# A change to a kernel

A Trainium2 kernel in Tile. Each change is traced through the code before it is run; then its result is given, and at the end why.

## The inputs

From the reference program:

~~~python
D_MODEL = 1024
BATCH = 1
SEQ = 2048
DEPTH = 1
DEC_BATCH = 8
DEC_SEQ = 4
PAST_LEN = 2048
PAGE_SIZE = 128
ATT_HEAD_DIM = 64
ATT_HEADS = (D_MODEL // 2) // ATT_HEAD_DIM
ATT_KV_HEADS = ATT_HEADS // 4
ATT_GROUP = ATT_HEADS // ATT_KV_HEADS
ATT_WIDTH = ATT_HEADS * ATT_HEAD_DIM
WINDOW = 128
NUM_BUCKETS = 32
MAX_DISTANCE = 128
HG_KEY = 128
HG_VAL = 128
HG_HEADS = (D_MODEL // 2) // HG_VAL
HG_WIDTH = HG_HEADS * HG_VAL
HG_FDIM = HG_HEADS * HG_KEY
HG_CHUNK = 64
MIX_WIDTH = ATT_WIDTH + HG_WIDTH
D_FF = ((8 * D_MODEL // 3 + 127) // 128) * 128
CONV_W = 3
RMS_EPS = 1e-6
SPLITS = (ATT_WIDTH, ATT_KV_HEADS * ATT_HEAD_DIM, ATT_KV_HEADS * ATT_HEAD_DIM,
          HG_FDIM, HG_FDIM, HG_WIDTH, HG_WIDTH)
PROJ_WIDTH = sum(SPLITS)
SPLIT_IDX = [sum(SPLITS[:i + 1]) for i in range(len(SPLITS) - 1)]
kernel_name = 'hymba_swa_sink_hgrn2_convffn_step'
_first_inputs = setup_inputs
_narrow_inputs = setup_inputs
~~~

The reference program's inputs, by name, type and shape:

~~~text
x_prompt: float32 [1, 2048, 1024]
x_sample: float32 [8, 4, 1024]
cache_k_win: float32 [1, 8, 128, 2, 64]
cache_v_win: float32 [1, 8, 128, 2, 64]
state_hgrn: float32 [1, 8, 4, 128, 128]
state_conv: float32 [1, 8, 2, 2816]
norm1_g: float32 [1, 1024]
w_in: float32 [1, 1024, 2816]
attn_sinks: float32 [1, 8]
rel_bias: float32 [32, 8]
lb_gamma: float32 [2, 512]
attn_out_g: float32 [1, 512]
hg_out_g: float32 [1, 512]
w_out: float32 [1, 1024, 1024]
norm2_g: float32 [1, 1024]
w_ffn_in: float32 [1, 1024, 5632]
conv_w: float32 [1, 3, 2816]
conv_b: float32 [1, 2816]
w_ffn_out: float32 [1, 2816, 1024]
final_g: float32 [1024]
~~~

## The kernel

This version passes the check below. Parts that the changes do not touch are left out, as marked.

~~~python
from bisect import insort
from contextlib import ExitStack, contextmanager
import numpy as np
import concourse.bass as bass
import concourse.tile as tile
from concourse import mybir
from concourse._compat import with_exitstack
F32 = mybir.dt.float32
F32R = mybir.dt.float32r
I32 = mybir.dt.int32
U8 = mybir.dt.uint8
BF16 = mybir.dt.bfloat16
AF = mybir.ActivationFunctionType
ALU = mybir.AluOpType
AX = mybir.AxisListType
P = 128
NMASK = 5 * 64 + 128
SEQ = 2048
NS = 32
KT = 8
NH = 4
DFF = 2816
NFF = DFF // P
EPS = 1e-6
NEG = -1.0e30
LEVELS = (64, 32, 16, 8, 4)
GROUPS = (2,) * 9 + (4,)
A_ORDER = (6, 7, 8, 9, 10, 11, 12, 13, 0, 1, 2, 3, 4, 5, 14, 15, 16, 17, 18, 19, 20, 21)
MIX_ORDER = (4, 5, 0, 1, 2, 3, 6, 7)
F_ORDER = []
for _g in range(1, len(GROUPS)):
    F_ORDER += [("w_fi", 4 * _g, 1024), ("w_fi", 4 * _g + 1, 1024)]
    F_ORDER += [(f"w_fo{_g - 1}", _v, 512) for _v in range(4)]
    F_ORDER += [("w_fi", 4 * _g + 2 + _i, 1024) for _i in range(2 * GROUPS[_g] - 2)]
F_LAST = [(f"w_fo{len(GROUPS) - 1}", _v, 1024) for _v in range(4)]
XTRA = 544
TQ = [512, 512, 512, 544]
BLK = [[(0, 512)]] * 3 + [[(0, 272), (272, 272)]]
V_N1, V_N2, V_NF, V_AG, V_HG, V_LB, V_CW, V_CB, V_SK, V_SR = 0, 8, 16, 24, 28, 32, 40, 106, 128, 136
V_N = 137
C_ID, C_M1 = 0, 128
C_N = 144
ENG = {mybir.EngineType.PE, mybir.EngineType.DVE, mybir.EngineType.Activation}
@with_exitstack
def hybrid_step(ctx, tc, ins, outs):
    nc = tc.nc
    LOOK, STEP, WAHEAD = 8, 2, 4
    WINDOW, GAP, AHEAD, PEN, SWITCH = 2.0, 0.4, 0.0, 4.0, 1.0
    P_EVAC, P_W, P_SIDE, P_N, P_A, P_H, P_FIN, P_START = 1.0, 0.5, 0.5, 0.5, 0.0, 0.0, 0.0, 0.5
    RESERVE = {"xx": 4}
    NSC = 0
    NORM, MIX = 0, 2
    clk = {"pe": 0.0, "act": 0.0, "dve": 0.0, "pool": 0.0, "sp": 0.0, "link": 0.0}
    wrote, used = {}, {}
    psum = set()
    nc.scalar.preload_act_table_set("natural_log_exp_and_others")
    table = ["e"]
    HOP = {("act", "dve"): 0.14, ("dve", "act"): 0.13, ("pe", "act"): 0.2, ("pe", "dve"): 0.2,
           ("dve", "pe"): 0.26, ("act", "pe"): 0.28}
    tiles, tracked, live, room, left = {}, {}, {}, {}, {}
    class Tile:
        def __init__(self, tag):
            self.tag, self.started, self.freed, self.closed = tag, False, False, False
            self.pend, self.writers = [], 0
    class Lane:
        def __init__(self, prio, background=False, lasting=False):
            self.q, self.tiles, self.kept = [], [], set()
            self.prio, self.background, self.lasting = prio, background, lasting
    class Op:
        def __init__(self, eng, cost, outs, srcs, fn, kind):
            self.eng, self.cost, self.outs, self.srcs, self.fn, self.kind = eng, cost, outs, srcs, fn, kind
            self.lane, self.done = None, False
    lanes = []
    ctx_lane = [None]
    class Part:
        def __init__(self, ap, part):
            self.ap, self.shape, self.dtype, self.name = ap, ap.shape, ap.dtype, f"{ap.tensor.name}#{part}"
        def bitcast(self, dt):
            p = Part(self.ap.bitcast(dt), 0)
            p.name = self.name
            return p
    def plain(a):
        return a.ap if isinstance(a, Part) else a
    def names(*aps):
        return [a.name if isinstance(a, Part) else a.tensor.name for a in aps if isinstance(a, Part) or hasattr(a, "tensor")]
    def tile_of(n):
        if n not in tiles:
            tiles[n] = Tile(None)
        return tiles[n]
    def alloc(pool, shape, dt, tag, name, bufs):
        t = pool.tile(shape, dt, tag=tag, name=name, bufs=bufs)
        n = t.tensor.name
        tiles[n] = Tile(tag)
        tracked.setdefault(tag, {})[n] = tiles[n]
        live.setdefault(tag, 0)
        left.setdefault(tag, [(0.0, "pe")] * bufs)
        room[tag] = bufs
        if ctx_lane[0] is not None:
            ctx_lane[0].tiles.append(n)
        return t
    def free(n, t):
        t.freed = True
        if t.started:
            live[t.tag] -= 1
            insort(left[t.tag], max(wrote.get(n, (0.0, "pe")), used.get(n, (0.0, "pe"))))
        tracked[t.tag].pop(n, None)
    def close(*ts):
        for a in ts:
            n = a if isinstance(a, str) else a.tensor.name
            t = tiles[n]
            t.closed = True
            if not t.pend and not t.freed and t.tag is not None:
                free(n, t)
    def keep(*ts):
        ctx_lane[0].kept.update(names(*ts))
    def ready_at(op):
        t = 0.0
        for n in op.srcs:
            w = wrote.get(n)
            if w:
                t = max(t, w[0] + (HOP.get((w[1], op.eng), 0.2) if w[1] != op.eng else 0.0))
        for n in op.outs:
            for w in (wrote.get(n), used.get(n)):
                if w:
                    t = max(t, w[0] + (HOP.get((w[1], op.eng), 0.2) if w[1] != op.eng else 0.0))
            x = tiles[n]
            if not x.started and x.tag is not None and left[x.tag]:
                w = left[x.tag][0]
                t = max(t, w[0] + (HOP.get((w[1], op.eng), 0.2) if w[1] != op.eng else 0.0))
        return t
    def note(eng, cost, outs, srcs, t):
        if eng == "dma":
            clk["sp"] += 0.48
            clk["link"] += cost
            t = max(t + cost, clk["sp"] + cost, clk["link"]) + 1.9
            for n in outs:
                wrote[n] = (t, eng)
            for n in srcs:
                used[n] = (t, eng)
            return
        clk[eng] = t = t + cost
        for n in srcs:
            used[n] = (t, eng)
        for n in outs:
            wrote[n] = (t, eng)
    def issue(op):
        at = max(ready_at(op), clk.get(op.eng, clk["pe"]))
        for n in {*op.outs, *op.srcs}:
            t = tiles[n]
            if op.lane is not None:
                t.pend.remove(op)
                t.writers -= n in op.outs
            if t.tag is not None and not t.started:
                t.started = True
                live[t.tag] += 1
                left[t.tag].pop(0)
        if op.lane is not None:
            op.lane.q.remove(op)
            if not op.lane.q and not op.lane.lasting:
                lanes.remove(op.lane)
        cost = op.cost
        if op.kind is not None and op.kind != table[0]:
            if op.kind == "e":
                nc.scalar.preload_act_table_set("natural_log_exp_and_others")
            cost += 1.28
            table[0] = op.kind
        note(op.eng, cost, op.outs, op.srcs, at)
        op.fn()
        op.done = True
        for n in {*op.outs, *op.srcs}:
            t = tiles[n]
            if t.closed and not t.pend and not t.freed and t.tag is not None:
                free(n, t)
    def blockers(op):
        b = []
        for n in op.srcs:
            for p in tiles[n].pend:
                if p is op:
                    break
                if n in p.outs:
                    b.append(p)
        for n in op.outs:
            for p in tiles[n].pend:
                if p is op:
                    break
                b.append(p)
        return b
    def blocked(op):
        for n in op.srcs:
            for p in tiles[n].pend:
                if p is op or not tiles[n].writers:
                    break
                if n in p.outs:
                    return True
        for n in op.outs:
            q = tiles[n].pend
            if q and q[0] is not op:
                return True
        return False
    def safe(tag, name):
# ... lines 201 to 204 left out
        for n, t in tracked[tag].items():
# ... lines 206 to 208 left out
            if own.background:
                continue
            ends = t.closed and all(p.lane is own for p in t.pend)
            d = demand.setdefault(own, [])
            if not t.started and n != name:
                d.append((t.pend[0].seq, 1))
            if ends:
# ... lines 216 to 230 left out
    def fits(op):
        for n in (*op.outs, *op.srcs):
            t = tiles[n]
            if t.tag is not None and not t.started:
                if op.lane is not None and op.lane.background and room[t.tag] - live[t.tag] <= RESERVE.get(t.tag, 0):
                    return False
                if not safe(t.tag, n):
                    return False
        return True
    seq = [0]
    def submit(eng, cost, outs, srcs, fn, kind=None):
        op = Op(eng, cost, outs, srcs, fn, kind)
        for n in (*outs, *srcs):
            tile_of(n)
        if ctx_lane[0] is None:
            b = blockers(op)
            if b:
                work(lambda: all(p.done for p in b), {p.lane for p in b})
            work(lambda: fits(op))
            issue(op)
            return
        seq[0] += 1
        op.seq = seq[0]
        op.lane = ctx_lane[0]
        op.lane.q.append(op)
        for n in {*outs, *srcs}:
            tiles[n].pend.append(op)
            tiles[n].writers += n in outs
    def choose(now, wanted=None):
        best, pick = None, None
        for rank, lane in enumerate(lanes):
            for op in lane.q[:LOOK]:
                r = ready_at(op)
                c = clk.get(op.eng, now)
                start = max(r, c)
                if wanted is None:
                    if op.eng == "pe":
                        if r > now + AHEAD:
                            continue
                    elif op.eng != "dma" and (r > now + GAP or start > now + WINDOW):
                        continue
                key = start - lane.prio + 0.02 * rank
                if wanted is not None and lane in wanted:
                    key -= PEN
                if op.kind is not None and op.kind != table[0]:
                    key += SWITCH
                if (best is None or key < best) and not blocked(op) and fits(op):
                    best, pick = key, op
        return pick
    def poll():
        while True:
            op = choose(clk["pe"])
            if op is None:
                return
            issue(op)
    def work(done, wanted=()):
        while not done():
            op = choose(clk["pe"], wanted)
            if op is None:
                raise RuntimeError("no lane can go on: " + str({t: (live[t], room[t]) for t in live}))
            issue(op)
    @contextmanager
    def on(lane):
        old, ctx_lane[0] = ctx_lane[0], lane
        yield
        ctx_lane[0] = old
    def lay(gen, prio=0.0, background=False):
        lane = Lane(prio, background)
        with on(lane):
            for _ in gen:
                pass
        for n in lane.tiles:
            if n not in lane.kept:
                close(n)
        if lane.q:
            lanes.append(lane)
        return lane
    def drain(*ls):
        work(lambda: not any(x.q for x in ls), ls)
    evac = Lane(P_EVAC, lasting=True)
    wlane = Lane(P_W, True, True)
    side = Lane(P_SIDE, lasting=True)
    lanes += [evac, wlane, side]
    def width_of(a):
        return int(np.prod(a.shape[1:]))
    def act(out, in_, func, claim=None, **kw):
        kind = {AF.Exp: "e", AF.Ln: "e", AF.Sigmoid: "s", AF.Silu: "u"}.get(func)
        ptrs = names(kw.get("bias"), kw.get("scale"))
        submit("act", 0.093 * (1 + len(ptrs)) + width_of(out) / 1200, names(out, kw.get("accum_out"), claim),
               names(in_) + ptrs, lambda: nc.scalar.activation(plain(out), plain(in_), func, **kw), kind)
    class Vector:
        def __getattr__(self, op):
            def make(*args, **kw):
                out = kw.get("out", args[0] if args else None)
                srcs = names(*args[1:], *(v for k, v in kw.items() if k not in ("out", "accum_out")))
                rate = 960
                if op in ("tensor_copy", "tensor_scalar"):
                    src = kw.get("in0", args[1] if len(args) > 1 else None)
                    rate *= 1 if src.tensor.name in psum else 2
                ptrs = len(names(kw.get("scalar"), kw.get("scalar1"), kw.get("scalar2")))
                submit("dve", 0.068 + 0.061 * ptrs + width_of(out) / rate, names(out, kw.get("accum_out")), srcs,
                       lambda: getattr(nc.vector, op)(*map(plain, args), **{k: plain(v) for k, v in kw.items()}))
            return make
    dve = Vector()
    def fill(t, v):
        submit("pool", 0.1 + width_of(t) / 1200, names(t), [], lambda: nc.gpsimd.memset(t, v))
    def mm(out, lhsT, rhs, start, stop):
        n = width_of(out)
        m = width_of(lhsT)
        submit("pe", 0.003 + (n / 2400 if lhsT.dtype == F32R else max(m, n) / 600), names(out), names(lhsT, rhs),
               lambda: nc.tensor.matmul(plain(out), lhsT=plain(lhsT), rhs=plain(rhs), start=start, stop=stop))
    def tr(out, in_, identity):
        submit("pe", 0.107, names(out), names(in_, identity), lambda: nc.tensor.transpose(out, in_, identity))
    def dma(dst, src):
        submit("dma", int(np.prod(dst.shape)) * 4 / 330e3, names(dst), names(src), lambda: nc.sync.dma_start(dst, src))
    cst = ctx.enter_context(tc.tile_pool(name="cst", bufs=1))
    wp = ctx.enter_context(tc.tile_pool(name="wp", bufs=2))
    xp = ctx.enter_context(tc.tile_pool(name="xp", bufs=1))
    sp = ctx.enter_context(tc.tile_pool(name="sp", bufs=1))
    pg = ctx.enter_context(tc.tile_pool(name="pg", bufs=1, space=bass.MemoryType.PSUM))
    pm = ctx.enter_context(tc.tile_pool(name="pm", bufs=1, space=bass.MemoryType.PSUM))
    dp = ctx.enter_context(tc.tile_pool(name="dp", bufs=1, space=bass.MemoryType.DRAM))
    NX, NA, NB, NL = 50, 8, 7, 5
    NRAW, NPAIR = 2, 3
    def xx(shape, name, dt=F32):
        return alloc(xp, shape, dt, "xx", name, NX)
    def ta(shape, name, dt=F32):
        return alloc(xp, shape, dt, "ta", name, NA)
    def tb(shape, name, dt=F32):
        return alloc(xp, shape, dt, "tb", name, NB)
    def ld(shape, name, dt=F32):
        return alloc(xp, shape, dt, "ld", name, NL)
    def bank(pool, shape, tag, name, bufs):
        t = alloc(pool, shape, F32, tag, name, bufs)
        psum.update(names(t))
        return t
    def gbank(shape, name):
        return bank(pg, shape, "g", name, 2)
    def obank(shape, name):
        return bank(pm, shape, "o", name, 2)
    def mbank(shape, name):
        return bank(pm, shape, "m", name, 4)
    ctx.enter_context(tc.manual_schedule(engines=ENG))
    def small(shape, name, bufs=4):
        return alloc(sp, shape, F32, "s_" + name, name, bufs)
    def hilo(src, hi, lo):
        act(hi, src, AF.Copy)
        dve.tensor_tensor(out=lo, in0=src, in1=hi.bitcast(F32), op=ALU.subtract)
    order = []
    for half in range(2):
        for q in (2 * half, 2 * half + 1):
            order += [("w_in", u, 1024) for u in A_ORDER]
        first = [("w_fi", u, 1024) for u in range(4)]
        order += [("w_out", u, 1024) for u in range(KT)] * 2 + first * 2
        order += F_ORDER + F_LAST * (half == 0)
    wtiles = {}
    wnext = {"load": 0, "take": 0, "done": 0}
    def prefetch(upto):
        while wnext["load"] < min(upto, len(order)):
            i = wnext["load"]
            name, u, n = order[i]
            with on(wlane):
                raw = alloc(wp, [P, 1024], F32, "raw", f"wr{i}", NRAW)
                hi, lo = (alloc(wp, [P, 1024], F32R, "hl", f"w{c}{i}", 2 * NPAIR) for c in "hl")
                dma(raw[:, :n], ins[name][u])
                act(hi[:, :n], raw[:, :n], AF.Copy, claim=lo)
                dve.tensor_tensor(out=lo[:, :n], in0=raw[:, :n], in1=hi[:, :n].bitcast(F32), op=ALU.subtract)
            close(raw)
            wtiles[i] = (hi, lo)
            wnext["load"] += 1
    def take(name, u, width):
        i = wnext["take"]
        assert order[i][:2] == (name, u), (order[i], name, u)
        prefetch(i + WAHEAD)
        wnext["take"] += 1
        n = order[i][2]
        return tuple(t[:, :n].rearrange("p (k f) -> p k f", f=width) for t in wtiles[i])
    def done():
        while wnext["done"] < wnext["take"]:
            close(*wtiles.pop(wnext["done"]))
            wnext["done"] += 1
    def gemm(out, terms):
        n = 3 * len(terms)
        i = 0
        for wh, wl, xh, xl in terms:
            for a, b in ((wh, xh), (wh, xl), (wl, xh)):
                mm(out, lhsT=a, rhs=b, start=(i == 0), stop=(i == n - 1))
                i += 1
                if i % STEP == 0:
                    poll()
    def tick():
        prefetch(wnext["take"] + WAHEAD)
        poll()
    PARTS = [(0, 128), (128, 128), (256, 256)]
    xraw = []
    vec = cst.tile([P, V_N], F32, tag="vec", name="vec")
    for o, n in PARTS:
        kk = 512 // n
        ts = []
        for k in range(0, KT, kk):
            t = xx([P, kk, n], f"xr0_{o}_{k}_")
            dma(t, ins["x0"][:, k:k + kk, o:o + n])
            ts.append(t)
        xraw.append(ts)
        if o == 0:
            dma(vec, ins["vec"])
            prefetch(2)
            for op in [op for op in wlane.q if op.eng == "dma"]:
                issue(op)
    con = cst.tile([P, C_N], F32, tag="con", name="con")
    dma(con, ins["con"])
    ident = con[:, C_ID:C_ID + P]
    reset = cst.tile([P, XTRA], BF16, tag="reset", name="reset")
    fill(reset, 1.0)
    fill(reset[:, 0:512:P], 0.0)
    fill(reset[:, 512:XTRA:4], 0.0)
    ones = cst.tile([P, P], F32, tag="ones", name="ones")
    fill(ones, 1.0)
    epsc = cst.tile([P, 1], F32, tag="epsc", name="epsc")
    fill(epsc, EPS)
    def rms_rstd(acc, q, dim, name, pcs=None):
        r = tb([P, TQ[q]], f"rs_{name}")
        for o, n in (BLK[q] if pcs is None else pcs):
            ps = mbank([P, n], f"ss_{name}")
            mm(ps, lhsT=ones, rhs=acc[:, o:o + n], start=True, stop=True)
            act(r[:, o:o + n], ps, AF.Ln, scale=1.0 / dim, bias=epsc)
            act(r[:, o:o + n], r[:, o:o + n], AF.Exp, scale=-0.5)
        return r
    def add_square(acc, x, name):
        t = (xx if acc is None and name not in ("an", "n1 ") else tb)([P, x.shape[1]], f"sq_{name.strip()}")
        act(t, x, AF.Square)
        if acc is None:
            return t
        dve.tensor_tensor(out=acc, in0=acc, in1=t, op=ALU.add)
        close(t)
        return acc
    accs = {}
    def squares(q, key, get, n, name=None):
        acc = None
        for k in range(n):
            acc = add_square(acc, get(k), name or key)
        keep(acc)
        accs[key, q] = acc
        yield
    def norm_hilo(q, key, get, n, goff, dim, dst, inplace=False):
        acc = accs.pop((key, q))
        r = rms_rstd(acc, q, dim, f"{key}{q}")
        close(acc)
        yield
        for k in range(n):
            x = get(k)
            h = x if inplace else tb([P, TQ[q]], f"h_{key}{q}")
            dve.scalar_tensor_tensor(out=h, in0=x, scalar=vec[:, goff + k:goff + k + 1], in1=r,
                                     op0=ALU.mult, op1=ALU.mult)
            hi, lo = (xx([P, TQ[q]], f"{c}_{key}{q}_{k}_", F32R) for c in ("hi", "lo"))
            keep(hi, lo)
            hilo(h, hi, lo)
            dst[0].append(hi)
            dst[1].append(lo)
    xn = {}
    def load_x(q, k, alloc=ld):
        t = alloc([P, TQ[q]], f"xr{q}_{k}_")
        dma(t, ins[f"x{q}"][:, k, :])
        return t
    def norm1_sum(q):
        return squares(q, "n1", lambda k: load_x(q, k), KT, name="n1 " if q == 2 else "n1")
    def norm1(q):
        xn[q] = ([], [])
        return norm_hilo(q, "n1", lambda k: load_x(q, k), KT, V_N1, 1024, xn[q], inplace=True)
    def norm1_parts():
        xn[0] = tuple([xx([P, TQ[0]], f"{c}_n10_{k}_", F32R) for k in range(KT)] for c in ("hi", "lo"))
        keep(*xn[0][0], *xn[0][1])
        for i, (o, n) in enumerate(PARTS):
            kk = 512 // n
            sq = [tb([P, kk, n], "sq_n1") for _ in xraw[i]]
            for j, (s, t) in enumerate(zip(sq, xraw[i])):
                if j % 2 == 0:
                    act(s, t, AF.Square)
# ... lines 509 to 512 left out
            ps = mbank([P, n], "ss_n10")
            m = kk * len(sq)
            for k in range(m):
                mm(ps, lhsT=ones, rhs=sq[k // kk][:, k % kk, :], start=(k == 0), stop=(k == m - 1))
            r = tb([P, n], "rs_n10")
            act(r, ps, AF.Ln, scale=1.0 / 1024, bias=epsc)
            act(r, r, AF.Exp, scale=-0.5)
            for k in range(KT):
                h = tb([P, n], "h_n10")
                dve.scalar_tensor_tensor(out=h, in0=xraw[i][k // kk][:, k % kk, :], scalar=vec[:, V_N1 + k:V_N1 + k + 1], in1=r,
                                         op0=ALU.mult, op1=ALU.mult)
                hi, lo = (Part(xs[k][:, o:o + n], i) for xs in xn[0])
                act(hi, h, AF.Copy)
                dve.tensor_tensor(out=lo, in0=h, in1=hi.bitcast(F32), op=ALU.subtract)
            close(*xraw[i])
            yield
    lay(norm1_parts(), P_START)
    lmask = cst.tile([P, NMASK], U8, tag="lmask", name="lmask")
    lmf = xx([P, NMASK], "lmf")
    dma(lmf, ins["lmask"])
    with on(side):
        act(lmask, lmf, AF.Copy)
    close(lmf)
    one_b = xx([32, 392], "one_b")
    dma(one_b, ins["one_b"])
    msk_b = xx([8, 384], "msk_b")
    dma(msk_b, ins["msk_b"])
    anti = xx([P, P], "anti")
    dma(anti, ins["anti"])
    scr = dp.tile([8, 384], F32, tag="scr", name="scr")
    bias = []
    def build_bias():
# ... lines 545 to 557 left out
        for h2 in range(4):
# ... lines 559 to 561 left out
            bt = cst.tile([P, 2, 256], F32, tag=f"bias{h2}", name=f"bias{h2}")
# ... lines 563 to 565 left out
    def bias_sample():
        bias_s = xx([P, 2, 160], "bias_s")
        sel = [ld([4, 4, P], "sel") for _ in range(2)]
        for z in range(2):
            dma(sel[z], ins["sel"][:, 4 * z:4 * z + 4, :])
        sps = mbank([P, 132], "sps")
        for h in range(8):
            mm(sps, lhsT=sel[h // 4][:, h % 4, :], rhs=bias[h // 2][0:4, h % 2, 0:132],
                             start=(h == 0), stop=(h == 7))
        for z in range(2):
            act(bias_s[:, z, 0:P], sps[:, 0:P], AF.Copy)
        bnew = xx([P, 4], "bnew")
        dve.tensor_copy(bnew, sps[:, P:132])
# ... lines 579 to 588 left out
    lbt = cst.tile([P, 3, NH], F32, tag="lbt", name="lbt")
# ... lines 590 to 593 left out
    with on(side):
        dve.tensor_tensor(out=lm, in0=g0, in1=g1, op=ALU.max)
        dve.tensor_tensor(out=e0, in0=g0, in1=lm, op=ALU.subtract)
        dve.tensor_tensor(out=e1, in0=g1, in1=lm, op=ALU.subtract)
        act(e0, e0, AF.Exp)
        act(e1, e1, AF.Exp)
# ... lines 600 to 603 left out
        dve.tensor_scalar(out=lbt[:, 1, :], in0=lm, scalar1=-1.0, scalar2=1.0, op0=ALU.mult, op1=ALU.add)
        dve.tensor_scalar(out=lbt[:, 2, :], in0=lm, scalar1=1.0, scalar2=None, op0=ALU.subtract)
    close(lm, e0, e1)
    ctail = cst.tile([P, NFF, 2], F32, tag="ctail", name="ctail")
# ... lines 608 to 613 left out
    gates = {}
    def prod(q, name, u, w, src, pname):
        xh, xl = src
        for o, n in BLK[q]:
            ps = gbank([P, n], pname)
            gemm(ps, [(w[0][:, k, :], w[1][:, k, :], xh[k][:, o:o + n], xl[k][:, o:o + n]) for k in range(KT)])
            with on(evac):
                yield o, n, ps
            close(ps)
    def att_proj(q):
        T = TQ[q]
        st = {}
        st["k"] = kh, kl = xx([P, T], f"kh{q}", F32R), xx([P, T], f"kl{q}", F32R)
        vt = st["vt"] = xx([P, T], f"vt{q}")
        st["kraw"] = alloc(sp, [P, P + NS], F32, "kraw", "kraw", 1) if q == 3 else None
        for u in range(6):
            if u == 2:
                qo = st["qo"] = alloc(xp, [P, 4, T], F32, "qo", f"qo{q}", 1)
            w = take("w_in", u, P)
            for o, n, ps in prod(q, "w_in", u, w, xn[q], "ga"):
                if u == 0:
                    hi, lo = kh[:, o:o + n], kl[:, o:o + n]
                    act(hi, ps, AF.Copy)
                    dve.tensor_tensor(out=lo, in0=ps, in1=hi.bitcast(F32), op=ALU.subtract)
                    if q == 3 and o > 0:
                        dve.tensor_copy(st["kraw"], ps[:, n - NS - P:n])
                elif u == 1:
                    act(vt[:, o:o + n], ps, AF.Copy)
                else:
                    act(qo[:, u - 2, o:o + n], ps, AF.Copy, scale=0.125)
# ... lines 644 to 650 left out
    def attention(q, st):
        (kh, kl), vt, qo = st["k"], st["vt"], st["qo"]
        kj = kprev[0]
        vp = []
        def pad_v(src):
            vtp = mbank([P, P], "vtp")
            tr(vtp, src, ident)
            v = xx([P, 8, 64], "vpad", F32R)
            fill(v.bitcast(F32), 0.0)
            src = vtp.rearrange("p (a d) -> p a d", a=2)
            act(v[:, 0:4:3, :], src, AF.Copy)
            dve.tensor_tensor(out=v[:, 4:8:3, :], in0=src, in1=v[:, 0:4:3, :].bitcast(F32), op=ALU.subtract)
            return v
# ... lines 664 to 670 left out
        def split_q(j):
            qh, ql = tb([P, 4, P], "qh", F32R), tb([P, 4, P], "ql", F32R)
            hilo(qo[:, :, j * P:(j + 1) * P], qh, ql)
            qhl[j] = (qh, ql)
# ... lines 675 to 716 left out
        def scale(u):
            j, kv, pt, vb, nk, den, es = u
            dve.tensor_tensor(out=den, in0=den, in1=es, op=ALU.add)
            dve.reciprocal(den, den)
            for c in range(4):
                p_ = pt[c // 2][:, c % 2, :]
                if c < NSC:
                    act(p_, p_, AF.Copy, scale=den[:, c:c + 1])
                else:
                    dve.tensor_scalar(out=p_, in0=p_, scalar1=den[:, c:c + 1], scalar2=None, op0=ALU.mult)
            return j, kv, pt, vb, nk
        opsd = {}
        def flip(u, kb):
            j, kv, pt, vb, nk = u
            tp = mbank([P, 4, P], "tp")
            for c in range(4):
                tr(tp[:, c, :], pt[c // 2][:, c % 2, kb * P:(kb + 1) * P], ident)
            th = tb([P, 4, P], "th", F32R)
            tl = tb([P, 4, P], "tl", F32R)
            act(th, tp, AF.Copy)
            dve.tensor_tensor(out=tl, in0=tp, in1=th.bitcast(F32), op=ALU.subtract)
            return u, kb, th, tl
# ... lines 739 to 892 left out
    def bview(t, b, w=512):
        return t[:, :w].rearrange("p (n two b) -> p n two b", two=2, b=b)
    def head_proj(q, h):
        T = TQ[q]
# ... lines 897 to 915 left out
    def gate_pair(q, h):
        T = TQ[q]
        raw = xx([P, T], "graw")
# ... lines 919 to 941 left out
    def hgrn(q, h, sg, qs):
        T = TQ[q]
# ... lines 944 to 951 left out
        A = xx([P, 4, P], "amat")
# ... lines 953 to 968 left out
        def level(b):
            e = ta([P, 512], "lev")
            ev, cv_, qv, kv_ = bview(e, b), bview(cb, b), bview(qs, b), bview(kk, b)
            n = 512 // (2 * b)
            dve.tensor_tensor(out=ev, in0=cv_, in1=cv_[:, :, 0:1, b - 1:b].to_broadcast([P, n, 2, b]), op=ALU.subtract)
            act(ev[:, :, 1, :], ev[:, :, 1, :], AF.Exp)
            act(ev[:, :, 0, :], ev[:, :, 0, :], AF.Exp, scale=-1.0)
            lev[b] = e
        def level2(b):
            ev, qv, kv_ = bview(lev[b], b), bview(qs, b), bview(kk, b)
            dve.tensor_tensor(out=ev[:, :, 1, :], in0=ev[:, :, 1, :], in1=qv[:, :, 1, :], op=ALU.mult)
            dve.tensor_tensor(out=ev[:, :, 0, :], in0=ev[:, :, 0, :], in1=kv_[:, :, 0, :], op=ALU.mult)
        def pairs(b):
            r0 = P - b
            ps = mbank([r0, 4, 64], "lps")
            for c in range(4):
                l = lev[b][:, c * P:(c + 1) * P]
                mm(ps[:, c, :], lhsT=l[:, :r0], rhs=bview(l, b, P)[:, :, 1, :], start=True, stop=True)
            li = LEVELS.index(b)
            m = lmask[:r0, 64 * li:64 * li + 64].rearrange("p (n b) -> p n b", b=b)
            dve.copy_predicated(out=A[:r0].rearrange("p c (n two b) -> p c n two b", two=2, b=b)[:, :, :, 1, :],
                                mask=m.unsqueeze(1).to_broadcast([r0, 4, 64 // b, b]),
                                data=ps.rearrange("p c (n b) -> p c n b", b=b))
# ... lines 992 to 1026 left out
        for c in range(4):
            S = ss[-1]
# ... lines 1029 to 1062 left out
    def hgrn_sample(h, ek, eq, vh):
# ... lines 1064 to 1068 left out
        A = small([NS, NS], "amats", 2)
# ... lines 1070 to 1099 left out
    bm = cst.tile([NS, 8], F32, tag="bm", name="bm")
# ... lines 1101 to 1109 left out
        def early(i):
            if ahead is not None and i == NORM:
                lay(norm1_sum(ahead), P_N, True)
                lay(norm1(ahead), P_N, True)
            if prev is not None and i == MIX:
                lay(split_mix(prev), P_N, True)
# ... lines 1116 to 1126 left out
    def split_mix(q):
        mh, ml = mhl[q] = ([], [])
        for k in MIX_ORDER:
            t = mixt.pop((q, k))
            mh.append(xx([P, TQ[q]], f"mh{q}{k}", F32R))
            act(mh[-1], t, AF.Copy)
            ml.append(xx([P, TQ[q]], f"ml{q}{k}", F32R))
            keep(mh[-1], ml[-1])
            dve.tensor_tensor(out=ml[-1], in0=t, in1=mh[-1].bitcast(F32), op=ALU.subtract)
            close(t)
            yield
    def mixer_out(q):
        t = []
        acc = None
        for u in range(KT):
            xr = ld([P, TQ[q]], f"xo{q}_{u}")
            with on(evac):
                dma(xr, ins[f"x{q}"][:, u, :])
            t.append(xx([P, TQ[q]], f"x1_{q}{u}"))
            w = take("w_out", u, P)
            for o, n, ps in prod(q, "w_out", u, w, mhl[q], "go"):
                dve.tensor_tensor(out=t[u][:, o:o + n], in0=xr[:, o:o + n], in1=ps, op=ALU.add)
            close(xr)
# ... lines 1150 to 1158 left out
    def norm2(q):
        x2[q] = ([], [])
        return norm_hilo(q, "n2", x1[q].__getitem__, KT, V_N2, 1024, x2[q])
    def ffn_in(q, gj, qi, yt, wa, wg, j):
        tap = [vec[:, V_CW + 22 * i + j:V_CW + 22 * i + j + 1] for i in range(3)]
        cb = vec[:, V_CB + j:V_CB + j + 1]
        T = TQ[q]
        a = tb([P, 514], "fa")
        with on(evac):
            act(a[:, 0:2], ctail[:, j, :], AF.Copy)
        parts = [(a[:, 0:512], a[:, 1:513], a[:, 2:514])]
        if q == 3:
            cs = cst_s[0]
            asv = small([P, 8, 6], "fas", 1)
            with on(evac):
                act(asv[:, :, 0:2], cs[:, j, :, :], AF.Copy)
            parts.append((asv[:, :, 0:4], asv[:, :, 1:5], asv[:, :, 2:6]))
        for o, n, ps in prod(q, "w_fi", 0, wa, x2[q], "fpa"):
            m = min(n, 512 - o)
            act(a[:, 2 + o:2 + o + m], ps[:, 0:m], AF.Copy)
            if m < n:
                act(asv[:, :, 2:6], ps[:, m:n].rearrange("p (b t) -> p b t", t=4), AF.Copy)
        s = tb([P, T], "fs")
        outs_ = [s[:, 0:512], s[:, 512:T].rearrange("p (b t) -> p b t", t=4)]
        with on(evac):
            act(ctail[:, j, :], a[:, 512:514], AF.Copy)
            if q == 3:
                act(cs[:, j], asv[:, :, 4:6], AF.Copy)
            for (a0, a1, a2), so in zip(parts, outs_):
                act(so, a2, AF.Identity, scale=tap[2], bias=cb)
                dve.scalar_tensor_tensor(out=so, in0=a1, scalar=tap[1], in1=so, op0=ALU.mult, op1=ALU.add)
# ... lines 1190 to 1194 left out
        if gj % 2 == 0:
            hi, lo = ta([P, T], "fyh", F32R), ta([P, T], "fyl", F32R)
        elif gj == 3:
            hi, lo = xx([P, T], "fyh", F32R), xx([P, T], "fyl", F32R)
        else:
            hi, lo = yt[:, 2 * qi, :T], yt[:, 2 * qi + 1, :T]
        for o, n, ps in prod(q, "w_fi", 0, wg, x2[q], "fpg"):
            dve.tensor_tensor(out=s[:, o:o + n], in0=s[:, o:o + n], in1=ps, op=ALU.mult)
        with on(evac):
            hilo(s, hi, lo)
        close(s)
        return hi, lo
    def y_tile(gj, j, T):
        return alloc(xp, [P, 4, T], F32R, "qo", f"yq{j}", 1) if gj == 1 else None
    def ffn_chunk(qs, gj, j, yt=None, qi0=0, after=None):
        wa = take("w_fi", 2 * j, P)
        wg = take("w_fi", 2 * j + 1, P)
        ys = []
        for qi, q in enumerate(qs):
            ys.append(ffn_in(q, gj, qi0 + qi, yt, wa, wg, j))
            if qi == len(qs) - 1:
                done()
            if after is not None:
                after(q)
            tick()
        return ys
    def add_out(q, u, w, ys, o, n):
        ps = (mbank if room["m"] - live["m"] >= room["o"] - live["o"] else obank)([P, n], "fpo")
        gemm(ps, [(w[0][j], w[1][j], ys[j][0][:, o:o + n], ys[j][1][:, o:o + n]) for j in range(len(ys))])
        t = x1[q][u][:, o:o + n]
        with on(evac):
            dve.tensor_tensor(out=t, in0=t, in1=ps, op=ALU.add)
        close(ps)
    def close_ys(ys):
        for n in {n for chunk in ys for pair in chunk for n in names(*pair)}:
            close(n)
    def ffn_out(qs, gi, ys, sums=False):
        for v in range(4):
            w = take(f"w_fo{gi}", v, 256)
            for qi, q in enumerate(qs):
                for u2 in range(2):
                    f = slice(u2 * P, u2 * P + P)
                    wu = [[t[:, j, f] for j in range(len(ys))] for t in w]
                    for o, n in BLK[q]:
                        add_out(q, 2 * v + u2, wu, [y[qi] for y in ys], o, n)
                    if sums:
                        with on(side):
                            accs["nf", q] = add_square(accs.get(("nf", q)), x1[q][2 * v + u2], "nf")
            done()
            tick()
        close_ys(ys)
    held = []
    def hold_last():
        for v in range(4):
            w = ([], [])
            for c in range(2):
                raw = ld([P, 512], "wk")
                dma(raw, ins[f"w_fo{len(GROUPS) - 1}"][v][:, 512 * c:512 * c + 512])
                hi, lo = xx([P, 512], f"wkh{v}{c}", F32R), xx([P, 512], f"wkl{v}{c}", F32R)
                hilo(raw, hi, lo)
                keep(hi, lo)
                for t, ts in zip((hi, lo), w):
                    t = t.rearrange("p (k f) -> p k f", f=256)
                    ts += [t[:, 0], t[:, 1]]
                yield
            held.append(w)
    def out_last(q, ys, pieces):
        for i, (o, n) in enumerate(pieces):
            acc = None
            for u in range(KT):
                w = [[t[:, P * (u % 2):P * (u % 2) + P] for t in ts] for ts in held[u // 2]]
                add_out(q, u, w, ys, o, n)
                with on(side):
                    acc = add_square(acc, x1[q][u][:, o:o + n], "nf")
            accs["nf", q] = acc
            lay(final(q, o, n), P_N)
    def final(q, o=0, n=0):
# ... lines 1272 to 1276 left out
        yield
        for k in range(KT):
            t = x1[q][k][:, w]
            dve.scalar_tensor_tensor(out=t, in0=t, scalar=vec[:, V_NF + k:V_NF + k + 1], in1=r[:, :n],
# ... lines 1281 to 1284 left out
    cst_s = [None]
    last = len(GROUPS) - 1
    for half in range(2):
        qa, qb = 2 * half, 2 * half + 1
# ... lines 1289 to 1293 left out
        if half == 1:
            work(lambda: not any("bias0" in n for x in lanes for op in x.q for n in op.srcs))
            cst_s[0] = cst.tile([P, NFF, 8, 2], F32, tag="bias0", name="cst_s")
            dma(cst_s[0], ins["conv_s"])
        drain(mixed)
        lay(norm2(qa), P_N)
# ... lines 1300 to 1307 left out
        for gi in range(1, last + 1):
            ys = [ffn_chunk(qs, 0, 2 * gi)]
            ffn_out(qs, *pend)
            if gi == last and half == 0:
                lay(norm1_sum(2), P_N)
            j = 2 * gi + 1
            ys.append(ffn_chunk(qs, 1, j, y_tile(1, j, TQ[qb])))
            pend = (gi, ys)
        ys.append(ffn_chunk(qs, 2, 2 * last + 2))
        def after(q):
            for a in x2.pop(q):
                close(*a)
            if half == 1 and q == qa:
                lay(hold_last(), P_N)
        ys.append(ffn_chunk(qs, 3, 2 * last + 3, after=after))
        if half == 0:
            lay(norm1(2), P_N)
            ffn_out(qs, last, ys, sums=True)
            for q in qs:
                lay(final(q), P_FIN)
                close(*x1[q])
        else:
            out_last(qa, [y[0] for y in ys], [(0, 512)])
            out_last(qb, [y[1] for y in ys], BLK[qb])
    drain(*lanes)
    dma(outs["ncp"], ctail)
    dma(outs["ncs"], cst_s[0])
def _buckets(n):
    n = np.maximum(n, 0)
    nf = np.maximum(n, 1).astype(np.float32)
    large = 16 + (np.log(nf / np.float32(16)) / np.float32(np.log(8.0)) * np.float32(16)).astype(np.int32)
    return np.where(n < 16, n, np.minimum(large, 31))
def _constants():
    con = np.zeros((P, C_N), np.float32)
    con[:, C_ID:C_ID + P] = np.eye(P)
    row = np.arange(P)
    for z in range(2):
        for b in range(8):
            con[:, C_M1 + 8 * z + b] = (row // 32 + 4 * z) == b
    lm = np.zeros((P, NMASK), np.float32)
    s = np.arange(P)[:, None]
    for li, b in enumerate(LEVELS):
        i = np.arange(64)
        t = ((i // b) * 2 * b + b + i % b)[None, :]
        lm[:, 64 * li:64 * li + 64] = (s // (2 * b) == t // (2 * b)) & (s % (2 * b) < b)
    t = np.arange(P)[None, :]
    lm[:, 320:448] = (s // 4 == t // 4) & (s <= t)
    u = np.arange(384)
    dist = 255 - u
    ok = (dist >= 0) & (dist < 128)
    onehot = (np.arange(32)[:, None] == _buckets(dist)[None, :]) & ok[None, :]
    msk = np.broadcast_to(np.where(ok, 0.0, NEG).astype(np.float32), (8, 384)).copy()
    sel = np.zeros((4, 8, P), np.float32)
    for r in range(P):
        t, h = (r % 32) // 8, r % 8
        sel[t, h, r] = 1
    bm = np.zeros((NS, 8), np.float32)
    bm[np.arange(NS), np.arange(NS) // 4] = 1
    return con, lm, onehot.astype(np.float32), msk, sel, bm, np.ascontiguousarray(np.eye(P, dtype=np.float32)[::-1])
def _tile_k(w):
    k = w.shape[0] // P
    return w.reshape(k, P, w.shape[1]).transpose(1, 0, 2).reshape(P, -1)
def _layout(i):
    a = {}
    x = np.concatenate([i["x_prompt"][0], i["x_sample"].reshape(NS, 1024)], 0)
    xt = x.T.reshape(KT, P, SEQ + NS).transpose(1, 0, 2)
    for q in range(4):
        a[f"x{q}"] = np.ascontiguousarray(xt[:, :, 512 * q:512 * q + TQ[q]])
    w = i["w_in"][0]
    qa = [np.concatenate([w[:, 64 * c:64 * c + 64], w[:, 256 + 64 * c:320 + 64 * c]], 1) for c in range(4)]
    units = [_tile_k(w[:, 512:640]), _tile_k(w[:, 640:768])] + [_tile_k(t) for t in qa]
# ... lines 1379 to 1385 left out
    for h in range(4):
        units.append(_tile_k(gh[:, P * h:P * h + P]))
    a["w_in"] = np.stack(units)
    wo = i["w_out"][0]
    rows = [np.concatenate([wo[64 * c:64 * c + 64], wo[256 + 64 * c:320 + 64 * c]], 0) for c in range(4)]
    rows += [wo[512 + P * h:640 + P * h] for h in range(4)]
    wo = np.concatenate([rows[k] for k in MIX_ORDER], 0)
    a["w_out"] = np.stack([_tile_k(wo[:, P * u:P * u + P]) for u in range(KT)])
    wf = i["w_ffn_in"][0]
    units = []
# ... lines 1396 to 1407 left out
    def col(v):
        return v.reshape(-1, P).T
    cw = i["conv_w"][0]
    lb = i["lb_gamma"]
    a["vec"] = np.ascontiguousarray(np.concatenate(
        [col(i["norm1_g"][0]), col(i["norm2_g"][0]), col(i["final_g"]), agp, col(i["hg_out_g"][0]),
         col(lb[0]), col(lb[1]), col(cw[0]), col(cw[1]), col(cw[2]), col(i["conv_b"][0]),
         np.broadcast_to(sink[None, :], (P, 8)), np.tile(sink, 16)[:, None]], 1))
# ... lines 1416 to 1424 left out
OUTS = {
    "y0": (P, KT, 512), "y1": (P, KT, 512), "y2": (P, KT, 512), "y3": (P, KT, 544),
    "nkp": (P, P), "nvp": (P, P), "nks": (P, NS), "nvs": (P, NS),
    "nkc": (P, 8, 124), "nvc": (124, 8, P), "nsp": (P, 4, P), "nss": (P, 4, 8, P),
# ... lines 1429 to 1432 left out
    def kv(t):
        return t.T.reshape(1, 1, P, 2, 64)
    def kvs(c, n):
        return np.concatenate([c, n.T.reshape(8, 4, P)], 1).reshape(1, 8, P, 2, 64)
# ... lines 1437 to 1444 left out
def kernel(**inputs):
# ... lines 1446 to 1449 left out
    ins = {n: nc.dram_tensor("in_" + n, a.shape, mybir.dt.from_np(a.dtype), kind="ExternalInput").ap()
           for n, a in arrays.items()}
    outs = {n: nc.dram_tensor("out_" + n, s, F32, kind="ExternalOutput").ap() for n, s in OUTS.items()}
    with tile.TileContext(nc) as tc:
        hybrid_step(tc, ins, outs)
    r = run_bass_kernel_spmd(nc, [{"in_" + n: a for n, a in arrays.items()}], core_ids=[0])
    got = r.results[0]
    res = _unlayout({n: np.asarray(got["out_" + n]) for n in OUTS})
    return tuple(np.ascontiguousarray(t, dtype=np.float32) for t in res)
~~~

## The check

Each version is built for the chip and then run in the instruction-level simulator with its race detector on. The run must end, and the outputs must be finite and agree with the reference within bounds. A version can fail by a data race, a semaphore race, a deadlock, NaN or inf, wrong values, a read of memory that it has not written, or a refusal by the build. The simulator fills memory that was never written with NaN and refuses most reads of bytes that still belong to an earlier tile. Tile gives a tile its slot at its first write; tiles of one tag take their slots in the order in which the code first writes them, while other ready work may be reordered; a deadlock over slots is found when the kernel is built.

## Change 1, to the kernel above

~~~diff
--- before.py
+++ after.py
@@ -53,6 +53,7 @@
     clk = {"pe": 0.0, "act": 0.0, "dve": 0.0, "pool": 0.0, "sp": 0.0, "link": 0.0}
     wrote, used = {}, {}
     psum = set()
+    IN_ORDER = "claims of weight tiles"
     nc.scalar.preload_act_table_set("natural_log_exp_and_others")
     table = ["e"]
     HOP = {("act", "dve"): 0.14, ("dve", "act"): 0.13, ("pe", "act"): 0.2, ("pe", "dve"): 0.2,
@@ -133,16 +134,18 @@
             clk["sp"] += 0.48
             clk["link"] += cost
             t = max(t + cost, clk["sp"] + cost, clk["link"]) + 1.9
-            for n in outs:
-                wrote[n] = (t, eng)
             for n in srcs:
                 used[n] = (t, eng)
+            for n in outs:
+                if n != IN_ORDER:
+                    wrote[n] = (t, eng)
             return
         clk[eng] = t = t + cost
         for n in srcs:
             used[n] = (t, eng)
         for n in outs:
-            wrote[n] = (t, eng)
+            if n != IN_ORDER:
+                wrote[n] = (t, eng)
     def issue(op):
         at = max(ready_at(op), clk.get(op.eng, clk["pe"]))
         for n in {*op.outs, *op.srcs}:
@@ -284,11 +287,16 @@
                 return
             issue(op)
     def work(done, wanted=()):
+        n = 0
         while not done():
             op = choose(clk["pe"], wanted)
             if op is None:
                 raise RuntimeError("no lane can go on: " + str({t: (live[t], room[t]) for t in live}))
             issue(op)
+            n += 1
+        if n:
+            drained.append((n, round(clk["pe"])))
+    drained = []
     @contextmanager
     def on(lane):
         old, ctx_lane[0] = ctx_lane[0], lane
@@ -316,7 +324,8 @@
     def act(out, in_, func, claim=None, **kw):
         kind = {AF.Exp: "e", AF.Ln: "e", AF.Sigmoid: "s", AF.Silu: "u"}.get(func)
         ptrs = names(kw.get("bias"), kw.get("scale"))
-        submit("act", 0.093 * (1 + len(ptrs)) + width_of(out) / 1200, names(out, kw.get("accum_out"), claim),
+        submit("act", 0.093 * (1 + len(ptrs)) + width_of(out) / 1200,
+               names(out, kw.get("accum_out"), claim) + [IN_ORDER] * (claim is not None),
                names(in_) + ptrs, lambda: nc.scalar.activation(plain(out), plain(in_), func, **kw), kind)
     class Vector:
         def __getattr__(self, op):
@@ -341,8 +350,10 @@
                lambda: nc.tensor.matmul(plain(out), lhsT=plain(lhsT), rhs=plain(rhs), start=start, stop=stop))
     def tr(out, in_, identity):
         submit("pe", 0.107, names(out), names(in_, identity), lambda: nc.tensor.transpose(out, in_, identity))
-    def dma(dst, src):
-        submit("dma", int(np.prod(dst.shape)) * 4 / 330e3, names(dst), names(src), lambda: nc.sync.dma_start(dst, src))
+    def dma(dst, src, claim=None):
+        eng = nc.sync if dst.dtype == src.dtype else nc.gpsimd
+        submit("dma", int(np.prod(dst.shape)) * 4 / 330e3, names(dst, claim) + [IN_ORDER] * (claim is not None), names(src),
+               lambda: eng.dma_start(dst, src))
     cst = ctx.enter_context(tc.tile_pool(name="cst", bufs=1))
     wp = ctx.enter_context(tc.tile_pool(name="wp", bufs=2))
     xp = ctx.enter_context(tc.tile_pool(name="xp", bufs=1))
@@ -383,6 +394,8 @@
         first = [("w_fi", u, 1024) for u in range(4)]
         order += [("w_out", u, 1024) for u in range(KT)] * 2 + first * 2
         order += F_ORDER + F_LAST * (half == 0)
+    again = {(name, u) for name, u, n in first} | {("w_in", u) for u in A_ORDER} | {("w_out", u) for u in range(KT)}
+    split = {}
     wtiles = {}
     wnext = {"load": 0, "take": 0, "done": 0}
     def prefetch(upto):
@@ -390,12 +403,20 @@
             i = wnext["load"]
             name, u, n = order[i]
             with on(wlane):
-                raw = alloc(wp, [P, 1024], F32, "raw", f"wr{i}", NRAW)
                 hi, lo = (alloc(wp, [P, 1024], F32R, "hl", f"w{c}{i}", 2 * NPAIR) for c in "hl")
-                dma(raw[:, :n], ins[name][u])
-                act(hi[:, :n], raw[:, :n], AF.Copy, claim=lo)
-                dve.tensor_tensor(out=lo[:, :n], in0=raw[:, :n], in1=hi[:, :n].bitcast(F32), op=ALU.subtract)
-            close(raw)
+                if (name, u) in split:
+                    for t, d in zip((hi, lo), split[name, u]):
+                        dma(t, d, claim=lo)
+                else:
+                    raw = alloc(wp, [P, 1024], F32, "raw", f"wr{i}", NRAW)
+                    dma(raw[:, :n], ins[name][u])
+                    act(hi[:, :n], raw[:, :n], AF.Copy, claim=lo)
+                    dve.tensor_tensor(out=lo[:, :n], in0=raw[:, :n], in1=hi[:, :n].bitcast(F32), op=ALU.subtract)
+                    close(raw)
+                    if (name, u) in again:
+                        split[name, u] = [dp.tile([P, 1024], F32, tag=f"{name}{u}{c}", name=f"{name}{u}{c}") for c in "hl"]
+                        for t, d in zip((hi, lo), split[name, u]):
+                            dma(d, t.bitcast(F32))
             wtiles[i] = (hi, lo)
             wnext["load"] += 1
     def take(name, u, width):
@@ -435,7 +456,7 @@
         if o == 0:
             dma(vec, ins["vec"])
             prefetch(2)
-            for op in [op for op in wlane.q if op.eng == "dma"]:
+            for op in [op for op in wlane.q if op.eng == "dma" and not blocked(op)]:
                 issue(op)
     con = cst.tile([P, C_N], F32, tag="con", name="con")
     dma(con, ins["con"])
@@ -1332,6 +1353,8 @@
     drain(*lanes)
     dma(outs["ncp"], ctail)
     dma(outs["ncs"], cst_s[0])
+    if drained:
+        print("drained", drained)
 def _buckets(n):
     n = np.maximum(n, 0)
     nf = np.maximum(n, 1).astype(np.float32)
~~~

### Trace

**Step 1: the hunks.**
1. New string `IN_ORDER`.
2. `note` records `used` before `wrote` on the dma path, and skips `IN_ORDER` in `wrote`.
3. `work` counts issues and appends to `drained`.
4. `act` with a claim gains `IN_ORDER` as an output name.
5. `dma` gains `claim`, and picks `nc.gpsimd` where dtypes differ.
6. `again` and `split` are new.
7. `prefetch` allocates tag "hl" before "raw" (2 slots). It stores the split pair to DRAM tiles [128, 1024] F32, and later reloads from them into F32R.
8. The early issue loop skips blocked DMAs.
9. A print at the end.

**Step 2: names.** Does the fake name break the bookkeeping? `submit` calls `tile_of(n)`, giving `Tile(None)`. In `ready_at`, `x.tag is not None` guards `left`; `issue`, `fits` and the freeing loop have the same guard. `names(...) + [IN_ORDER] * True` is list plus list. The second reload has outs `[lo, lo, IN_ORDER]`. `for n in {*outs, *srcs}` appends once and counts one writer, and `issue` removes once. The counts balance.

**Step 3: helper edits.** `drained` is assigned right after `def work`, before any call to it. `n` is local to `work`. The dma path of `note` reorders writes to two different dictionaries, with no effect.

**Step 4: first trips.** `prefetch(2)` queues, for w_in units 6 and 7: raw dma, act, dve, store h, store l, each twice. The early loop now sees six dma ops. Store h has source hi, whose `pend` is [act, dve, store h] with `writers` 1, so `blocked` finds the act in `p.outs` and returns True. Store l is blocked by act and dve. Only the two raw loads issue, filling two raw slots. Without the new condition a store would have been emitted before its data; the condition shuts that out.

Does `t.bitcast(F32)` keep the tensor name? The pending list depends on it. `fill(v.bitcast(F32), 0.0)` in `pad_v` bitcasts a whole tile in the same form and is then followed by tracked writes to v, so tracking relies on that name already. No printed line gives bitcast another tensor name.

**Step 5: which units repeat, and are all bytes written?** `again` holds w_fi 0..3, 22 w_in units and 8 w_out units: 34 units, 68 DRAM tiles of 512 KiB, about 34 MiB of HBM. All three entries in `order` have n = 1024, so `hi[:, :n]` and `lo[:, :n]` are the whole tiles and the store `dma(d, t.bitcast(F32))` reads no unwritten byte. F_ORDER starts at w_fi 4, so no 0..3 unit comes from there. Each DRAM tile has its own tag with bufs=1, and none is reused. The reload reads what the store wrote under `split[name, u]`.

**Step 6: store to reload order.** A middle trip: the closest repeat is w_fi 0 at distance 4. Could the reload overtake the store? In the queue, d has `pend` [store, reload]. The reload has d as source and the store has it in outs, so `blocked` holds it. After emission the store is on the SP queue and the reload on the GpSimd queue. The Trainium skill's page "DMA: Bandwidth & Descriptors" says that two DMAs are not ordered by queue, and that the later one must wait for the first's full completion semaphore. The DRAM bytes belong to a Tile tile from `dp`, the same pool as `scr`, so the read-after-write dependency is tracked and a semaphore wait is generated. Ordered.

**Step 7: operand legality of the reload.** Destination F32R, source F32. The same page states that a cast during DMA is GpSimd only, and that a float32r destination always casts. `eng = nc.sync if dst.dtype == src.dtype else nc.gpsimd` chooses GpSimd. The store is F32 to F32 through bitcast and goes through sync. Both sides are SBUF and DRAM, with no PSUM. Values: hi and lo were rounded to F32R when act and dve wrote them, so a second rounding changes nothing. The matmul still reads a tile whose writer has an F32R output. Raw loads and other calls remain F32 to F32 in the printed lines; the views in `build_bias` are left out.

**Step 8: slots of "hl".** Six slots, three pairs. Is a slot handed over while a store still reads it? `done` closes the pair, but `close` frees only if `not t.pend`. A queued store keeps it live until `issue` frees it. On the device the store is an accessor of the tile, and the tile's release depends on all accessors, so the next writer waits for the store's completion. This also covers a GpSimd reload into a slot whose earlier readers are matmuls.

Claims: the first reload has outs hi, lo, `IN_ORDER`, and marks both as started. Thus a pair takes two of six together. A reload has no raw load in front and could otherwise claim ahead of an earlier act; the `IN_ORDER` `pend` list forbids it, because `q[0] is not op` blocks. Weight i+1 cannot take a pair before weight i. `fits` for this first op is checked name by name: with live at 5 it would pass for both and reach 7. Is 5 reachable? Claims raise live by 2, while frees can differ within a pair: store h may issue while store l is pending, so after close live can be 5. Then `left[t.tag].pop(0)` for the second tile would meet an empty list.

**Step 9: that suspicion followed.** For 5, a closed pair must have one member free and one still pending. `close` runs from `done`, after the main thread emitted all matmuls on the pair. The pending one would be a lo whose store l is unissued while store h has gone, with the two other pairs claimed. With `room - live <= 0` false at live 5, `fits` passes. The last matmul on a claimed pair lies later than its stores' readiness, and `choose` sees an unblocked store among the first 8 ops with no time gate for "dma". Its key is start minus 0.5 plus 0.02 times the lane's rank, with start from `clk.get("dma", now)` and `ready_at`. The store becomes ready at the write of lo plus 0.2, roughly when the first matmul can start, and 24 matmuls with `poll()` every `STEP` = 2 follow. `poll` keeps issuing until `choose` returns None, and an unblocked store in the window is never skipped there. Any unblocked store in the window is therefore out before the pair's last matmul. Stores of weight i sit ahead of later ops, so they are in the window. By `done`, none remains. Live stays even; closed.

**Step 10: deadlock.** Can the wlane head stall for ever? Raw slots free after the dve op, which stands earlier in the queue; stores need no slot; reloads need a pair freed by `done`. On the Pool queue, reloads sit beside memsets such as vpad. A reload waits on a DRAM store and on releases emitted earlier, and a later memset is not needed by those. The sequence as emitted is executable, so no cycle appears. DVE locking the shared port delays descriptor writing but ends with the instruction. `safe` is partly left out, but wlane is background as before.

**Step 11: end.** Last trips: in half 1 these units are all reloads, and `drain(*lanes)` empties wlane. SBUF space is unchanged.

**Step 12: weighing.** No fault was found. The riskiest new access is the GpSimd reload of DRAM bytes written from SP. The tracked `dp` tile closes it, with `blocked` keeping emission order. The remaining doubts are builder treatment of the F32R cast and slot planning in unseen lines. The forecast is that the version will pass.

Verdict before the run: it passes the check (chance of passing: 82 in 100).

### Result

The version passed the check.

## Why change 1 passed

A near version read memory that it had not written, or went out of bounds:

~~~text
RuntimeError: Attempt to read data for sbuf tensor wh0_84 (id: 9) accessed memory that's uninitialized
~~~

From that version to this one:

~~~diff
--- before.py
+++ after.py
@@ -457,5 +457,5 @@
             dma(vec, ins["vec"])
             prefetch(2)
-            for op in [op for op in wlane.q if op.eng == "dma"]:
+            for op in [op for op in wlane.q if op.eng == "dma" and not blocked(op)]:
                 issue(op)
     con = cst.tile([P, C_N], F32, tag="con", name="con")
~~~

The easiest place to break is the early loop right after `prefetch(2)`. It calls `issue(op)` directly and so skips the `blocked` test that `choose` makes. After the change, each of the two prefetched units queues a raw load, an act, a dve op and the two stores `dma(d, t.bitcast(F32))`. The queue therefore holds six DMA ops: two raw loads and four stores.

For weight 0, the `pend` list of hi is act, dve, store h. The act is an unissued writer, so `blocked` is true for store h, and likewise for store l. With `and not blocked(op)` only the raw loads leave early. The stores go out later through `choose`.

The near version lacked that condition. Its message names `wh0_84`, which fits the tile named `f"w{c}{i}"` with c = h and i = 0. The likely reader is store h of weight 0, emitted before `act(hi[:, :n], raw[:, :n], AF.Copy, claim=lo)`. Tile cannot make a read wait for a write that the code emits after it.

The deciding rule comes from the code's own queue: an op may be emitted only after its sources' pending writers. The message confirms it. Before the change the old filter was safe, because the weight lane's only DMAs were raw loads, which read no tile. Behaviour on a chip: not run.

The trace in hindsight. The forecast was right. Step 4 decided it: six DMA ops, two raw loads issued, four stores held, and "Without the new condition a store would have been emitted before its data". The near run shows that failure.



Recounted: 4 + 22 + 8 = 34 units, 68 DRAM tiles of 512 KiB, 34 MiB; closest repeat 4; 24 matmuls for eight terms.

The pass settles, for the simulator, the doubt over the F32R reload and the store-to-reload order. Step 4's belief that `bitcast` keeps the tensor name rested on analogy with `pad_v`, and the pass fits it. The slot argument in steps 8 and 9 used printed lines, but `safe` is partly left out.

To carry over. When a change adds ops of a kind that a hand-written loop selects by engine and issues directly, check that the loop still tests each op's pending writers, as the normal scheduling path does.
